# A change to a kernel

A Trainium2 kernel in Tile. Each change is traced through the code before it is run; then its result is given, and at the end why.

## The inputs

From the reference program:

~~~python
D_MODEL = 1024
BATCH = 1
SEQ = 1024
DEPTH = 1
POOL_WINDOWS = (2, 4, 8, 16)
POOL_WIDTH = D_MODEL // 2
POOL_GROUP = POOL_WIDTH // len(POOL_WINDOWS)
N_HEADS = 8
QK_NOPE = 64
QK_ROPE = 32
QK_HEAD = QK_NOPE + QK_ROPE
V_HEAD = 64
ATTN_WIDTH = N_HEADS * V_HEAD
Q_LORA = D_MODEL // 4
KV_LORA = D_MODEL // 8
MIX_WIDTH = POOL_WIDTH + ATTN_WIDTH
IN_SPLITS = (POOL_WIDTH, POOL_WIDTH, Q_LORA, KV_LORA, QK_ROPE, ATTN_WIDTH)
IN_WIDTH = sum(IN_SPLITS)
ROPE_THETA = 10000.0
Q_BLOCK = 128
EPS = 1e-6
kernel_name = "hybrid_pool_mla_adaln_encoder_layer"
_drawn_inputs = setup_inputs
def setup_inputs(seed: int = 0) -> dict:
    key = jax.random.key(seed)
    ks = jax.random.split(key, 20)
    L, D = DEPTH, D_MODEL
    nrm = lambda k, shape, fan: jax.random.normal(k, shape, jnp.float32) * fan ** -0.5
    gain = lambda k, shape: 1.0 + 0.05 * jax.random.normal(k, shape, jnp.float32)
    return {
        "x": jax.random.normal(ks[0], (BATCH, SEQ, D), jnp.float32),
        "c": jax.random.normal(ks[1], (BATCH, D), jnp.float32),
        "positions": jnp.tile(jnp.arange(SEQ, dtype=jnp.int32)[None, :], (BATCH, 1)),
        "ada_w": nrm(ks[2], (L, D, 3 * D), D) * 0.5,
        "ada_b": 0.02 * jax.random.normal(ks[3], (L, 3 * D), jnp.float32),
        "norm_g": gain(ks[4], (L, D)),
        "w_in": nrm(ks[5], (L, D, IN_WIDTH), D),
        "pool_w": nrm(ks[6], (L, len(POOL_WINDOWS), POOL_GROUP, POOL_GROUP), POOL_GROUP),
        "pool_scale": gain(ks[7], (L, POOL_WIDTH)),
        "g_q_lat": gain(ks[8], (L, Q_LORA)),
        "w_uq": nrm(ks[9], (L, Q_LORA, N_HEADS * QK_HEAD), Q_LORA),
        "g_kv_lat": gain(ks[10], (L, KV_LORA)),
        "w_ukv": nrm(ks[11], (L, KV_LORA, N_HEADS * (QK_NOPE + V_HEAD)), KV_LORA),
        "g_qnorm": gain(ks[12], (L, QK_HEAD)),
        "g_knorm": gain(ks[13], (L, QK_HEAD)),
        "w_out": nrm(ks[14], (L, MIX_WIDTH, D), MIX_WIDTH),
    }
def setup_inputs(seed=0):
    import zlib
    import numpy as np
    out = dict(_drawn_inputs(seed))
    spreads = {}
    factors = {'ada_b': 5.407,
     'norm_g': 5.913,
     'pool_scale': 8.0,
     'g_q_lat': 8.0,
     'w_uq': 4.902,
     'g_kv_lat': 8.0,
     'g_qnorm': 8.0,
     'g_knorm': 8.0}
    for name, (base, spread) in spreads.items():
        noise = np.random.default_rng([zlib.crc32(name.encode()), seed]).standard_normal(out[name].shape)
        drawn = base * np.exp(spread * noise) if base else spread * noise
        out[name] = __import__('jax').numpy.asarray(drawn.astype(out[name].dtype))
    for name, factor in factors.items():
        out[name] = (out[name] * factor).astype(out[name].dtype)
    return out
~~~

## The kernel

This version passes the check below.

~~~python
from contextlib import ExitStack
import concourse.bass as bass
import concourse.tile as tile
from concourse import mybir
from concourse._compat import with_exitstack
from concourse.masks import make_identity
F32 = mybir.dt.float32
F32R = mybir.dt.float32r
F16 = mybir.dt.float16
I32 = mybir.dt.int32
AF = mybir.ActivationFunctionType
ALU = mybir.AluOpType
AX = mybir.AxisListType
PSUM = bass.MemoryType.PSUM
P = 128
S = 1024
D = 1024
NK = 8
H = 8
LAT = 416
HD = 96
HW = 97
VW = 130
EPS = 1e-6
WINDOWS = (2, 4, 8, 16)
MAGIC = 12582912.0
TWO_PI_PARTS = (6.28125, 0.001934051513671875, 1.255422830581665e-06, 2.430839973754928e-10)
INV_2PI = 0.15915494309189535
GC = 384
XH = 6
XS = (0, 1)
YX = (1, 2)
SMK = 0
SQ = 512
TBK = 4
YS = (8, 9, 10, 11, 12, 13)
NF = 6
LAG = 6
RR = (2,)
RSP = (1, 2, 3, 4)
RSL = (1, 2, 3, 4)
AF0 = (1, 5)
AFL = (2, 6)
ON = (2, 2)
TS = (4, 6)
VH = (4, 5, 6, 7)
GTG = ("xl5", "xh6", "xl6", "xh7")
RT = ("xh4", "xl4", "xh5", "xh1")
LN2 = 0.6931471805599453
SM_AB, SM_NG, SM_GL, SM_PS, SM_INV, SM_EDGE, SM_N = 0, 24, 32, 35, 39, 55, 119
@with_exitstack
def body(ctx, tc, small, cond, xT, ada_sc, ada_sh, ada_gt, w_lat, w_fm, pool_w, w_uq, w_ukv, gains, pos, w_out, out):
    nc = tc.nc
    V, A, G, T, SY = nc.vector, nc.scalar, nc.gpsimd, nc.tensor, nc.sync
    def f32(ap):
        return ap.bitcast(F32)
    cp = ctx.enter_context(tc.tile_pool(name="const", bufs=1))
    wp = ctx.enter_context(tc.tile_pool(name="wring", bufs=2))
    xp = ctx.enter_context(tc.tile_pool(name="xsplit", bufs=1))
    def const(shape, name, dt=F32):
        return cp.tile(shape, dt, tag=name, name=name)
    sm = const([P, SM_N], "small")
    adab_s = sm[:, SM_AB:SM_AB + 24]
    ng_s = sm[:, SM_NG:SM_NG + 8]
    glat_s = sm[:, SM_GL:SM_GL + 3]
    ps_s = sm[:, SM_PS:SM_PS + 4]
    inv_s = sm[:, SM_INV:SM_INV + 16]
    edge_s = sm[:, SM_EDGE:SM_EDGE + 64]
    ident = const([P, P], "ident")
    make_identity(nc, ident)
    identr = const([P, P], "identr", F32R)
    V.tensor_copy(identr, ident)
    ones = const([P, P], "ones")
    V.memset(ones, 1.0)
    ebias = const([P, 1], "ebias")
    V.memset(ebias, 6.0 * LN2)
    ab1 = const([P, NK], "ab1")
    a_col = const([P, NK], "a_col")
    shift = const([P, NK], "shift")
    gate = const([P, NK], "gate")
    rstd = const([P, NK], "rstd")
    rb = const([P, S], "rb")
    bias_fm = const([P, 12], "bias_fm")
    vsc = const([P, 1], "vsc")
    ksc = const([P, 1], "ksc")
    esc = const([P, 1], "esc")
    nesc = const([P, 1], "nesc")
    xh = [xp.tile([P, S], F32R, tag=f"xh{k}", name=f"xh{k}") for k in range(NK)]
    xl = [xp.tile([P, S], F32R, tag=f"xl{k}", name=f"xl{k}") for k in range(NK)]
    def mod_col(dst, w, cb):
        V.scalar_tensor_tensor(w, w, 1.0, cb, ALU.mult, ALU.mult, accum_out=dst)
    def rsqrt0(y, v):
        V.tensor_scalar(y.bitcast(I32), v.bitcast(I32), 1, None, ALU.logical_shift_right)
        V.tensor_scalar(y.bitcast(I32), y.bitcast(I32), -1.0, 1597463007.0, ALU.mult, ALU.add)
    def rsqrt_(tmp, dst, ssq, n, d):
        v, t = tmp[:, 0, :n], tmp[:, 1, :n]
        V.tensor_scalar(v, ssq, 1.0 / d, EPS, ALU.mult, ALU.add)
        rsqrt0(dst, v)
        for _ in range(3):
            V.tensor_tensor(t, dst, dst, ALU.mult)
            V.scalar_tensor_tensor(t, t, -0.5, v, ALU.mult, ALU.mult)
            V.scalar_tensor_tensor(dst, t, 1.5, dst, ALU.add, ALU.mult)
    pre = ctx.enter_context(ExitStack())
    bank = pre.enter_context(tc.tile_pool(name="psB", bufs=7, space=PSUM))
    smallp = pre.enter_context(tc.tile_pool(name="psC", bufs=1, space=PSUM))
    def bk(name):
        return bank.tile([P, 512], F32, tag="b", name=name)
    def sbk(name):
        return smallp.tile([P, 512], F32, tag="sm", name=name)
    fm_ps = {}
    def fm_weights(i):
        raw = wp.tile([P, NK, P], F32, tag="raw", name=f"fraw{i}")
        SY.dma_start(raw, w_fm[i])
        hi = wp.tile([P, NK, P], F32R, tag="whi", name=f"whi{i}")
        lo = wp.tile([P, NK, P], F32R, tag="wlo", name=f"wlo{i}")
        for k in range(NK):
            ak = a_col[:, k:k + 1]
            A.activation(hi[:, k, :], raw[:, k, :], AF.Copy, scale=ak)
            V.scalar_tensor_tensor(lo[:, k, :], raw[:, k, :], ak, f32(hi[:, k, :]), ALU.mult, ALU.subtract)
        return raw, hi, lo
    def fm_bias(i, pb):
        G.tensor_tensor(pb, pb, shift.unsqueeze(2).broadcast_to([P, NK, P]), ALU.mult)
        for n in (4, 2, 1):
            G.tensor_tensor(pb[:, :n], pb[:, :n], pb[:, n:2 * n], ALU.add)
        psb = sbk(f"psb{i}")
        T.matmul(psb[:, 0:1], pb[:, 0, :], ones[:, 0:1], start=True, stop=True)
        V.tensor_copy(bias_fm[:, i:i + 1], psb[:, 0:1])
    def fm_mm(i, hi, lo, k0=0, k1=NK):
        if k0 == 0:
            fm_ps[i] = [bk(f"fps{i}_{n}") for n in range(2)]
        ps = fm_ps[i]
        for k in range(k0, k1):
            for j, (w, x_) in enumerate(((hi, xh), (hi, xl), (lo, xh))):
                for n in range(2):
                    T.matmul(ps[n], w[:, k, :], x_[k][:, n * 512:(n + 1) * 512],
                             start=(k == 0 and j == 0), stop=(k == NK - 1 and j == 2))
        return ps
    fm_w = {}
    def fm_tile(i):
        if i not in fm_w:
            fm_w[i] = fm_weights(i)
        raw, hi, lo = fm_w.pop(i)
        if i + 1 < 12:
            fm_w[i + 1] = fm_weights(i + 1)
        ps = fm_mm(i, hi, lo)
        fm_bias(i, raw)
        return ps
    tab = ctx.enter_context(ExitStack())
    tb = tab.enter_context(tc.tile_pool(name="tab", bufs=1, side="right"))
    TA = tb.tile([P, NK, 32], F32, tag="TA", name="TA")
    TB = tb.tile([P, NK, 32], F32, tag="TB", name="TB")
    krr = tb.tile([P, NK, 32], F32, tag="krr", name="krr")
    rqk = tb.tile([P, 2, NK, H], F32, tag="rqk", name="rqk")
    up = ctx.enter_context(ExitStack())
    mp = up.enter_context(tc.tile_pool(name="mid", bufs=1, side="right"))
    lat = mp.tile([P, NK, LAT], F32, tag="lat", name="lat")
    rlat = mp.tile([P, 2, NK], F32, tag="rlat", name="rlat")
    gn = rb[:, 704:896].rearrange("p (i c) -> p i c", i=2)
    ggk = mp.tile([P, 64], F32, tag="ggk", name="ggk")
    gqr, gkr = gn[:, 0, 64:], gn[:, 1, 64:]
    KA = krr
    KB = mp.tile([P, NK, 32], F32, tag="KB", name="KB")
    pos_i = mp.tile([P, NK], I32, tag="pos_i", name="pos_i")
    posf = mp.tile([P, NK], F32, tag="posf", name="posf")
    wu_tags = ("wuqh", "wuql", "wkvh", "wkvl")
    with ExitStack() as pa:
        ap = pa.enter_context(tc.tile_pool(name="pA", bufs=1))
        cb = ap.tile([P, D], F32, tag="cb", name="cb")
        SY.dma_start(sm, small)
        SY.dma_start(cb, cond)
        A.activation(cb, cb, AF.Silu)
        wlh = [ap.tile([P, LAT], F32R, tag=f"wlh{k}", name=f"wlh{k}") for k in range(NK)]
        wll = [ap.tile([P, LAT], F32R, tag=f"wll{k}", name=f"wll{k}") for k in range(NK)]
        wlr = [ap.tile([P, LAT], F32, tag=f"wlr{k}", name=f"wlr{k}") for k in range(NK)]
        sumsq = ap.tile([P, S], F32, tag="sumsq", name="sumsq")
        a_raw = ap.tile([P, NK], F32, tag="a_raw", name="a_raw")
        sh_raw = ap.tile([P, NK], F32, tag="sh_raw", name="sh_raw")
        NT1 = 7
        lps = [bk(f"lps{t}") for t in range(NT1)]
        def lat_mm(ps, t, k, passes=(0, 1, 2)):
            ts_ = slice(t * P, (t + 1) * P)
            for i in passes:
                l, r = ((xh, wlh), (xh, wll), (xl, wlh))[i]
                T.matmul(ps[:, :LAT], l[k][:, ts_], r[k], start=(k == 0 and i == 0),
                         stop=(k == NK - 1 and i == 2))
        ascs = []
        for k in range(NK):
            pool, tag = (wp, "raw") if k in (0, 1, 6, 7) else (mp, wu_tags[k - 2])
            ascs.append(pool.tile([P, D], F32, tag=tag, name=f"asc{k}"))
        def lat_prep(k):
            xr = ap.tile([P, S], F32, tag="xr", name=f"xr{k}", bufs=3)
            asc = ascs[k]
            SY.dma_start(asc, ada_sc[k])
            if k == 0:
                V.tensor_scalar(ab1, adab_s[:, 8:16], 1.0, None, ALU.add)
            SY.dma_start(xr, xT[k])
            SY.dma_start(wlr[k], w_lat[k])
            mod_col(a_raw[:, k:k + 1], asc, cb)
            V.tensor_scalar(a_col[:, k:k + 1], a_raw[:, k:k + 1], ab1[:, k:k + 1], ng_s[:, k:k + 1],
                            ALU.add, ALU.mult)
            A.activation(xh[k], xr, AF.Copy)
            G.tensor_tensor(xl[k], xr, f32(xh[k]), ALU.subtract)
            A.activation(wlh[k], wlr[k], AF.Copy, scale=a_col[:, k:k + 1])
            V.scalar_tensor_tensor(wll[k], wlr[k], a_col[:, k:k + 1], f32(wlh[k]), ALU.mult, ALU.subtract)
            return xr
        def lat_sq(k, xr):
            if k == 0:
                A.activation(sumsq, xr, AF.Square)
            else:
                sq = ap.tile([P, S], F32, tag="sq", name=f"sq{k}", bufs=2)
                A.activation(sq, xr, AF.Square)
                for eng, c_ in ((V, slice(0, SQ)), (G, slice(SQ, S))):
                    eng.tensor_tensor(sumsq[:, c_], sumsq[:, c_], sq[:, c_], ALU.add)
        def small_loads():
            SY.dma_start(gn, gains)
            SY.dma_start(pos_i, pos)
        def tables():
            V.tensor_tensor(ggk, gn[:, 0, 0:64], gn[:, 1, 0:64], ALU.mult)
            gm = rb[:, 512:704].rearrange("p (i c) -> p i c", i=3)
            p2 = ap.tile([P, 4], F32, tag="p2", name="p2")
            for i, g_ in enumerate((ggk, gqr, gkr)):
                n = g_.shape[1]
                V.scalar_tensor_tensor(gm[:, i, :n], g_, -1.0, g_, ALU.mult, ALU.max)
                V.tensor_reduce(p2[:, i:i + 1], gm[:, i, :n], AX.X, ALU.max)
            V.tensor_scalar(p2[:, 0:3], p2[:, 0:3], 1e-15, 1e15, ALU.max, ALU.min)
            V.tensor_scalar(p2[:, 0:3].bitcast(I32), p2[:, 0:3].bitcast(I32), 0x7F800000, None, ALU.bitwise_and)
            V.tensor_tensor(p2[:, 3:4], p2[:, 1:2], p2[:, 2:3], ALU.mult)
            V.tensor_tensor(p2[:, 3:4], p2[:, 3:4], p2[:, 0:1], ALU.max)
            V.tensor_scalar(esc, p2[:, 3:4], 1.0 / 1024.0, None, ALU.mult)
            V.tensor_scalar(nesc, p2[:, 3:4], -1.0 / 1024.0, None, ALU.mult)
            V.reciprocal(ksc, p2[:, 3:4])
            V.tensor_scalar(ksc, ksc, 8.0, None, ALU.mult)
            V.tensor_scalar(gkr, gkr, p2[:, 1:2], None, ALU.mult)
            V.reciprocal(p2[:, 1:2], p2[:, 1:2])
            V.tensor_scalar(gqr, gqr, p2[:, 1:2], None, ALU.mult)
            ang, kk, sn, cs = (rb[:, j * P:j * P + P].rearrange("p (t c) -> p t c", t=NK) for j in range(4))
            V.tensor_copy(posf, pos_i)
            V.tensor_tensor(ang, posf.unsqueeze(2).broadcast_to([P, NK, 16]),
                            inv_s.unsqueeze(1).broadcast_to([P, NK, 16]), ALU.mult)
            for m in (4096.0, 1.0):
                V.tensor_scalar(kk, ang, INV_2PI / m, MAGIC, ALU.mult, ALU.add)
                V.tensor_scalar(kk, kk, MAGIC, None, ALU.subtract)
                for part in TWO_PI_PARTS:
                    V.scalar_tensor_tensor(ang, kk, -part * m, ang, ALU.mult, ALU.add)
            V.tensor_scalar(ang, ang, 3.1415925, -3.1415925, ALU.min, ALU.max)
            V.scalar_tensor_tensor(kk, ang, -1.0, ang, ALU.mult, ALU.max)
            V.tensor_scalar(kk, kk, -1.0, 1.5707963267948966, ALU.mult, ALU.add)
            A.activation(sn, ang, AF.Sin)
            A.activation(cs, kk, AF.Sin)
            for ta, tb_, g in ((TA, TB, gqr), (KA, KB, gkr)):
                for hf in range(2):
                    c_ = slice(hf * 16, hf * 16 + 16)
                    gb = g[:, c_].unsqueeze(1).broadcast_to([P, NK, 16])
                    V.tensor_tensor(ta[:, :, c_], cs, gb, ALU.mult)
                    V.tensor_tensor(tb_[:, :, c_], sn, gb, ALU.mult)
        xrs = {0: lat_prep(0)}
        for k in range(NK):
            if k + 1 < NK:
                xrs[k + 1] = lat_prep(k + 1)
            for passes in ((0,), (1,), (2,)):
                for t in range(NT1):
                    lat_mm(lps[t], t, k, passes)
            lat_sq(k, xrs[k])
            if k == SMK:
                small_loads()
            if k == TBK:
                tables()
        for t in range(NT1):
            A.activation(lat[:, t, :], lps[t][:, :LAT], AF.Copy)
        fraw0, fhi0, flo0 = fm_weights(0)
        pst = sbk("pst")
        for t in range(NK):
            T.matmul(pst[:, t:t + 1], sumsq[:, t * P:(t + 1) * P], ones[:, 0:1], start=True, stop=True)
        rsqrt_(ap.tile([P, 2, NK], F32, tag="rx", name="rx"), rstd, pst[:, :NK], NK, D)
        lp7 = bk("lps7")
        for k in range(NK):
            lat_mm(lp7, 7, k)
        A.activation(lat[:, 7, :], lp7[:, :LAT], AF.Copy)
        for d in range(NK):
            if d < 4:
                ash = mp.tile([P, D], F32, tag=wu_tags[d], name=f"ash{d}")
            elif d < 7:
                ash = ap.tile([P, D], F32, tag="xr", name=f"ash{d}", bufs=3)
            else:
                ash = ap.tile([P, D], F32, tag="sq", name=f"ash{d}", bufs=2)
            SY.dma_start(ash, ada_sh[d])
            mod_col(sh_raw[:, d:d + 1], ash, cb)
        V.tensor_tensor(shift, sh_raw, adab_s[:, 0:8], ALU.add)
        fm_mm(0, fhi0, flo0, 0, 3)
        fm_mm(0, fhi0, flo0, 3, 5)
        for t in range(NK):
            dg = ap.tile([P, P], F32, tag="dg", name=f"dg{t}", bufs=3)
            V.tensor_scalar(dg, ident, rstd[:, t:t + 1], None, ALU.mult)
            if t % 4 == 0:
                pr = bk(f"pr{t}")
            T.matmul(pr[:, (t % 4) * P:(t % 4 + 1) * P], ones, dg, start=True, stop=True)
            if t % 4 == 3:
                A.activation(rb[:, (t - 3) * P:(t + 1) * P], pr, AF.Copy)
        fm_mm(0, fhi0, flo0, 5, 8)
        fm_w[1] = fm_weights(1)
        lacc = ap.tile([P, LAT], F32, tag="lacc", name="lacc")
        for k in range(NK):
            if k == 0:
                V.tensor_scalar(lacc, wlr[k], shift[:, 0:1], None, ALU.mult)
            else:
                V.scalar_tensor_tensor(lacc, wlr[k], shift[:, k:k + 1], lacc, ALU.mult, ALU.add)
        pbl = sbk("pbl")
        T.matmul(pbl[:, :LAT], ones, lacc, start=True, stop=True)
        lbias = lacc
        A.activation(lbias, pbl[:, :LAT], AF.Copy)
        lssq = const([P, 2, NK], "lssq")
        for t in range(NK):
            V.scalar_tensor_tensor(lat[:, t, :], lat[:, t, :], rstd[:, t:t + 1], lbias, ALU.mult, ALU.add)
            for j, (c0, c1) in enumerate(((0, 256), (256, 384))):
                jk = ap.tile([P, 256], F32, tag="ljk", name=f"ljk{t}{j}", bufs=2)
                A.activation(jk[:, :c1 - c0], lat[:, t, c0:c1], AF.Square, accum_out=lssq[:, j, t:t + 1])
        wuqh = mp.tile([P, 2, 768], F32R, tag="wuqh", name="wuqh")
        wuql = mp.tile([P, 2, 768], F32R, tag="wuql", name="wuql")
        wkvh = mp.tile([P, 1024], F32R, tag="wkvh", name="wkvh")
        wkvl = mp.tile([P, 1024], F32R, tag="wkvl", name="wkvl")
        for k in range(2):
            uqr = ap.tile([P, 768], F32, tag="xr", name=f"uqr{k}", bufs=3)
            SY.dma_start(uqr, w_uq[:, k, :])
            A.activation(wuqh[:, k, :], uqr, AF.Copy, scale=glat_s[:, k:k + 1])
            V.scalar_tensor_tensor(wuql[:, k, :], uqr, glat_s[:, k:k + 1], f32(wuqh[:, k, :]),
                                   ALU.mult, ALU.subtract)
        ukr = ap.tile([P, 1024], F32, tag="xr", name="ukr", bufs=3)
        SY.dma_start(ukr, w_ukv)
        A.activation(wkvh, ukr, AF.Copy, scale=glat_s[:, 2:3])
        V.scalar_tensor_tensor(wkvl, ukr, glat_s[:, 2:3], f32(wkvh), ALU.mult, ALU.subtract)
        rsqrt_(cp.tile([P, 2, NK], F32, tag="rq", name="rq"), rlat[:, 0, :], lssq[:, 0, :], NK, 256)
        rsqrt_(cp.tile([P, 2, NK], F32, tag="rk", name="rk"), rlat[:, 1, :], lssq[:, 1, :], NK, 128)
        sqv = ap.tile([P, 512], F32, tag="sq", name="sqv", bufs=2)
        A.activation(sqv, ukr[:, 512:], AF.Square, scale=glat_s[:, 2:3])
        pv = sbk("pv")
        T.matmul(pv, ones, sqv, start=True, stop=True)
        vmx = const([P, 1], "vmx")
        V.tensor_reduce(vmx, pv, AX.X, ALU.max)
        V.tensor_scalar(vmx, vmx, float(P), 1e-30, ALU.mult, ALU.max)
        vbits = const([P, 1], "vbits")
        rsqrt0(vbits, vmx)
        V.tensor_scalar(vbits.bitcast(I32), vbits.bitcast(I32), 0x7F800000, None, ALU.bitwise_and)
        V.tensor_scalar(vsc, vbits, 4096.0, None, ALU.mult)
        fm_bias(0, fraw0)
    qp = ctx.enter_context(tc.tile_pool(name="qkv", bufs=1, reuse_waits="tile"))
    QT = qp.tile([P, NK, H, HD], F32, tag="QT", name="QT")
    KT = qp.tile([P, NK, H, HD], F32, tag="KT", name="KT")
    VT = qp.tile([P, NK, H, VW], F16, tag="VT", name="VT")
    G.memset(VT[:, :, :, 64:65], 1.0)
    yp = [qp.tile([P, S], F32, tag="yp0", name="yp0")]
    upl = up.enter_context(tc.tile_pool(name="pU", bufs=1, side="right"))
    ssq = upl.tile([P, 2, NK, H], F32, tag="ssq", name="ssq")
    kr2 = upl.tile([P, NK], F32, tag="kr2", name="kr2")
    rkv = upl.tile([P, NK], F32, tag="rkv", name="rkv")
    V.tensor_scalar(rkv, rlat[:, 1, :], vsc, None, ALU.mult)
    def rope_key():
        V.tensor_tensor(KA, lat[:, :, 384:416], KA, ALU.mult)
        V.tensor_tensor(KB, lat[:, :, 384:416], KB, ALU.mult)
        V.tensor_tensor(krr[:, :, 0:16], KA[:, :, 0:16], KB[:, :, 16:32], ALU.subtract)
        V.tensor_tensor(krr[:, :, 16:32], KA[:, :, 16:32], KB[:, :, 0:16], ALU.add)
    def rb_mul(dst, ps):
        for n in range(2):
            V.tensor_tensor(dst[:, n * 512:(n + 1) * 512], ps[n], rb[:, n * 512:(n + 1) * 512], ALU.mult)
    def up_tr(t):
        pt = sbk(f"pt{t}")
        for j in range(3):
            T.transpose(pt[:, j * P:(j + 1) * P], lat[:, t, j * P:(j + 1) * P], ident)
        lth = upl.tile([P, 3, P], F32R, tag="lth", name=f"lth{t}", bufs=2)
        ltl = upl.tile([P, 3, P], F32R, tag="ltl", name=f"ltl{t}", bufs=2)
        p3 = pt[:, :384].rearrange("p (j c) -> p j c", j=3)
        A.activation(lth, p3, AF.Copy)
        V.tensor_tensor(ltl, p3, f32(lth), ALU.subtract)
        return lth, ltl
    def up_tok(t, lth, ltl):
        rq = rlat[:, 0, t:t + 1]
        rk = rlat[:, 1, t:t + 1]
        for n in range(2):
            pq = bk(f"pq{t}{n}")
            i = 0
            for j in range(2):
                for l, r in ((lth, wuqh), (lth, wuql), (ltl, wuqh)):
                    T.matmul(pq[:, :384], l[:, j, :], r[:, j, n * 384:(n + 1) * 384], start=(i == 0), stop=(i == 5))
                    i += 1
            pqv = pq[:, :384].rearrange("p (h d) -> p h d", h=4)
            A.activation(QT[:, t, n * 4:n * 4 + 4, :], pqv, AF.Copy, scale=rq)
            A.activation(pqv, pqv, AF.Square, scale=rq)
            V.tensor_reduce(ssq[:, 0, t, n * 4:n * 4 + 4], pqv, AX.X, ALU.add)
        pkv = []
        for n in range(2):
            pk = bk(f"pk{t}{n}")
            for i, (l, r) in enumerate(((lth, wkvh), (lth, wkvl), (ltl, wkvh))):
                T.matmul(pk, l[:, 2, :], r[:, n * 512:(n + 1) * 512], start=(i == 0), stop=(i == 2))
            pkv.append(pk.rearrange("p (h d) -> p h d", h=H))
        V.scalar_tensor_tensor(KT[:, t, :, 0:64], pkv[0], rk, ggk.unsqueeze(1).broadcast_to([P, H, 64]),
                               ALU.mult, ALU.mult)
        A.activation(pkv[0], pkv[0], AF.Square, scale=rk)
        V.tensor_reduce(ssq[:, 1, t, :], pkv[0], AX.X, ALU.add)
        A.activation(VT[:, t, :, 0:64], pkv[1], AF.Copy, scale=rkv[:, t:t + 1])
        V.scalar_tensor_tensor(VT[:, t, :, 65:129], pkv[1], rkv[:, t:t + 1], VT[:, t, :, 0:64],
                               ALU.mult, ALU.subtract)
        jk = upl.tile([P, 32], F32, tag="jk", name=f"jk{t}", bufs=2)
        A.activation(jk, lat[:, t, 384:416], AF.Square, accum_out=kr2[:, t:t + 1])
    def up_norm():
        V.tensor_tensor(ssq[:, 1], ssq[:, 1], kr2.unsqueeze(2).broadcast_to([P, NK, H]), ALU.add)
        tmp = upl.tile([P, 2, P], F32, tag="lth", name="rh", bufs=2)
        rsqrt_(tmp, rqk.rearrange("p a t h -> p (a t h)"), ssq.rearrange("p a t h -> p (a t h)"), 2 * NK * H, 96)
        V.tensor_scalar(rqk[:, 0], rqk[:, 0], 128.0 * HD ** -0.5, None, ALU.mult)
        V.tensor_scalar(rqk[:, 1], rqk[:, 1], ksc, None, ALU.mult)
    rb_mul(yp[0], fm_ps[0])
    raw, hi, lo = fm_w.pop(1)
    fm_mm(1, hi, lo, 0, 5)
    lt = up_tr(0)
    fm_mm(1, hi, lo, 5, 8)
    fm_bias(1, raw)
    for t in range(NK):
        if t == 2:
            fm_w[2] = fm_weights(2)
        nxt = up_tr(t + 1) if t + 1 < NK else None
        up_tok(t, *lt)
        lt = nxt
    A.activation(yp[0], yp[0], AF.Silu, bias=bias_fm[:, 0:1])
    rope_key()
    up_norm()
    up.close()
    gp = ctx.enter_context(tc.tile_pool(name="gates", bufs=1, reuse_waits="tile"))
    yp += [gp.tile([P, S], F32, tag=f"yp{i}", name=f"yp{i}") for i in range(1, 4)]
    dpx = ctx.enter_context(ExitStack())
    dp = dpx.enter_context(tc.tile_pool(name="pD", bufs=1, side="right", reuse_waits="tile"))
    def pool_sums(gi, ps):
        w = WINDOWS[gi]
        u = dp.tile([P, S + 16], F32, tag="t0", name=f"u{gi}")
        G.memset(u[:, 0:8], 0.0)
        G.memset(u[:, S + 8:], 0.0)
        uc = u[:, 8:S + 8]
        rb_mul(uc, ps)
        A.activation(uc, uc, AF.Identity, bias=bias_fm[:, 2 * gi + 1:2 * gi + 2])
        s_ = gp.tile([P, S + 16], F32, tag="gT0", name=f"s{gi}_0")
        G.tensor_tensor(s_[:, 1:S + 15], u[:, 0:S + 14], u[:, 1:S + 15], ALU.add)
        lo_, m = 1, 1
        for lev in range(gi):
            n_ = gp.tile([P, S + 16], F32, tag=f"gT{1 - lev % 2}", name=f"s{gi}_{lev + 1}")
            l2, h2 = lo_ + m, S + 16 - lo_ - m
            G.tensor_tensor(n_[:, l2:h2], s_[:, l2 - m:h2 - m], s_[:, l2 + m:h2 + m], ALU.add)
            s_, lo_, m = n_, l2, m * 2
        hw = w // 2
        V.tensor_tensor(s_[:, 8:8 + hw], s_[:, 8:8 + hw], edge_s[:, gi * 16:gi * 16 + hw], ALU.mult)
        V.tensor_tensor(s_[:, S + 8 - hw:S + 8], s_[:, S + 8 - hw:S + 8],
                        edge_s[:, gi * 16 + 8:gi * 16 + 8 + hw], ALU.mult)
        sc = s_[:, 8:S + 8]
        V.scalar_tensor_tensor(sc, sc, 1.0 / w, uc, ALU.mult, ALU.subtract)
        dh = gp.tile([P, S], F32R, tag="gT2", name=f"dh{gi}")
        dl = gp.tile([P, S], F32R, tag="gT3", name=f"dl{gi}")
        A.activation(dh, sc, AF.Copy)
        V.tensor_tensor(dl, sc, f32(dh), ALU.subtract)
        return dh, dl
    def pool_map(gi, dh, dl):
        pwr = dp.tile([P, P], F32, tag="pwr", name=f"pwr{gi}")
        SY.dma_start(pwr, pool_w[gi])
        pwh = dp.tile([P, P], F32R, tag="pwh", name=f"pwh{gi}")
        pwl = dp.tile([P, P], F32R, tag="pwl", name=f"pwl{gi}")
        V.tensor_copy(pwh, pwr)
        V.tensor_tensor(pwl, pwr, f32(pwh), ALU.subtract)
        sg = yp[gi]
        for n in range(2):
            c_ = slice(n * 512, (n + 1) * 512)
            pp = bk(f"pps{gi}{n}")
            for j, (w_, d_) in enumerate(((pwh, dh), (pwh, dl), (pwl, dh))):
                T.matmul(pp, w_, d_[:, c_], start=(j == 0), stop=(j == 2))
            V.scalar_tensor_tensor(sg[:, c_], pp, ps_s[:, gi:gi + 1], sg[:, c_], ALU.mult, ALU.mult)
    def up_tail(t):
        V.tensor_tensor(QT[:, t], QT[:, t], rqk[:, 0, t, :].unsqueeze(2).broadcast_to([P, H, HD]), ALU.mult)
        V.tensor_tensor(KT[:, t, :, 0:64], KT[:, t, :, 0:64],
                        rqk[:, 1, t, :].unsqueeze(2).broadcast_to([P, H, 64]), ALU.mult)
        V.tensor_tensor(KT[:, t, :, 64:], krr[:, t, :].unsqueeze(1).broadcast_to([P, H, 32]),
                        rqk[:, 1, t, :].unsqueeze(2).broadcast_to([P, H, 32]), ALU.mult)
        ra = dp.tile([P, H, 32], F32, tag="ra", name=f"ra{t}")
        rbt = dp.tile([P, H, 32], F32, tag="rbt", name=f"rbt{t}")
        V.tensor_tensor(ra, QT[:, t, :, 64:], TA[:, t, :].unsqueeze(1).broadcast_to([P, H, 32]), ALU.mult)
        V.tensor_tensor(rbt, QT[:, t, :, 64:], TB[:, t, :].unsqueeze(1).broadcast_to([P, H, 32]), ALU.mult)
        V.tensor_tensor(QT[:, t, :, 64:80], ra[:, :, 0:16], rbt[:, :, 16:32], ALU.subtract)
        V.tensor_tensor(QT[:, t, :, 80:96], ra[:, :, 16:32], rbt[:, :, 0:16], ALU.add)
    pend = None
    for gi in range(4):
        if gi == 0:
            up_tail(0)
        else:
            rb_mul(yp[gi], fm_tile(2 * gi))
            A.activation(yp[gi], yp[gi], AF.Silu, bias=bias_fm[:, 2 * gi:2 * gi + 1])
        ps = fm_tile(2 * gi + 1) if gi else fm_ps[1]
        if pend is not None:
            pool_map(*pend)
        pend = (gi, *pool_sums(gi, ps))
        if gi:
            up_tail(2 * gi - 1)
            up_tail(2 * gi)
    up_tail(7)
    gT = [None] * 4
    def gate_tile(i, ps):
        gT[i] = gp.tile([P, S], F32, tag=f"gT{i}", name=f"gT{i}")
        rb_mul(gT[i], ps)
        A.activation(gT[i], gT[i], AF.Silu, bias=bias_fm[:, 8 + i:9 + i])
    gate_tile(0, fm_tile(8))
    ps = fm_tile(9)
    pool_map(*pend)
    gate_tile(1, ps)
    dpx.close()
    tab.close()
    dpx = ctx.enter_context(ExitStack())
    dp = dpx.enter_context(tc.tile_pool(name="pD2", bufs=1, side="right", reuse_waits="tile"))
    ep = ctx.enter_context(tc.tile_pool(name="pE", bufs=2, reuse_waits="tile"))
    qs, ks = {}, {}
    srcs = {}
    def src_init(b, tiles):
        srcs[b] = tiles
        for w in range(2):
            V.memset(tiles[w][:, :, :, 0:1], 0.0)
            V.memset(tiles[w][:, :, :, HW:], 0.0)
        V.memset(tiles[1][:, 0, :, 0:1], 1.0)
    def conv_hi(h, w, t0=0, t1=NK):
        V.tensor_copy(srcs[h % 2][w][:, 0, t0:t1, 1:HW], (QT, KT)[w][:, t0:t1, h, :])
    def conv_lo(h, w, eng, t0=0, t1=NK):
        s_ = srcs[h % 2][w]
        eng.tensor_tensor(s_[:, 1, t0:t1, 1:HW], (QT, KT)[w][:, t0:t1, h, :], s_[:, 0, t0:t1, 1:HW], ALU.subtract)
    def turn(h, w):
        if w == 0 and h > 1:
            G.memset(srcs[h % 2][0][:, 0, 0:4, 0:1], 0.0)
        if h == 0:
            d_ = (dp.tile([P, 2, S], F16, tag="t2", name="q0") if w == 0 else
                  dp.tile([P, 2, S], F16, tag="t3", name="k0"))
        else:
            d_ = xp.tile([P, 2, S], F16, tag=f"x{'hl'[w]}{h % 3}", name=f"{'qk'[w]}{h}")
        SY.dma_start_transpose(d_.rearrange("p a (t c) -> p (a t) c", c=P),
                               srcs[h % 2][w].rearrange("p a t c -> p (a t c)"))
        (qs, ks)[w][h] = (d_[:, 0], d_[:, 1])
    mx0 = ep.tile([P, 4, 2], F32, tag="mx", name="mx0")
    def first_max(qt, n):
        ps = bk(f"rs0{qt}{n}")
        T.matmul(ps, qs[0][0][:HW, qt * P:(qt + 1) * P], ks[0][0][:HW, n * 512:(n + 1) * 512],
                 start=True, stop=True)
        V.tensor_reduce(mx0[:, qt, n:n + 1], ps, AX.X, ALU.max)
    def prep_max(h, qt):
        ps = rsp.tile([P, 2, 512], F32, tag="r", name=f"rs{h}{qt}")
        for n in range(2):
            T.matmul(ps[:, n], qs[h][0][:HW, qt * P:(qt + 1) * P], ks[h][0][:HW, n * 512:(n + 1) * 512],
                     start=True, stop=True)
        s_ = srcs[h % 2][0]
        V.tensor_reduce(s_[:, 0, qt, 0:1], ps, AX.XY, ALU.max, negate=True)
        if qt == 3:
            SY.dma_start_transpose(qs[h][0][:, 0:512].rearrange("p (t c) -> p t c", c=P),
                                   s_[:, 0, 0:4, :].rearrange("p t c -> p (t c)"))
    def first_row():
        nm = ep.tile([P, 4], F32R, tag="nm", name="nm0")
        V.tensor_reduce(nm, mx0, AX.X, ALU.max, negate=True)
        ps = bk("row0")
        for i in range(4):
            T.matmul(ps[0:1, i * P:(i + 1) * P], nm[:, i:i + 1], identr, start=True, stop=True)
        A.activation(qs[0][0][0:1, 0:512], ps[0:1, :], AF.Copy)
    src_init(0, [dp.tile([P, 2, NK, P], F16, tag=f"t{w}", name=f"src0{w}") for w in range(2)])
    for w in (1, 0):
        conv_hi(0, w)
        conv_lo(0, w, V)
        turn(0, w)
    gate_tile(2, fm_tile(10))
    raw, hi, lo = fm_w.pop(11)
    for j in range(8):
        ps = fm_mm(11, hi, lo, j, j + 1)
        if 2 <= j < 6:
            first_max(j - 2, 0)
            first_max(j - 2, 1)
        if j == 4:
            src_init(1, [xp.tile([P, 2, NK, P], F16, tag=f"x{a}3", name=f"src1{a}") for a in "hl"])
            for w in (1, 0):
                conv_hi(1, w)
                conv_lo(1, w, G)
                turn(1, w)
        if j == 6:
            first_row()
    fm_bias(11, raw)
    gT[3] = gp.tile([P, S], F32, tag="gT3", name="gT3")
    rb_mul(gT[3], ps)
    pre.close()
    ctx.enter_context(tc.manual_schedule())
    stp = ctx.enter_context(tc.tile_pool(name="psS", bufs=2, space=PSUM, reuse_waits="tile"))
    avp = ctx.enter_context(tc.tile_pool(name="psV", bufs=1, space=PSUM, reuse_waits="tile"))
    rsp = ctx.enter_context(tc.tile_pool(name="psR", bufs=1, space=PSUM, reuse_waits="tile"))
    jobs = [(h, st_ // 4, st_ % 4) for h in range(H) for st_ in range(8)]
    stt, pfs, pas, pts, bps = {}, {}, {}, {}, {}
    rings = {"a": [0, (xp, "xl5"), (xp, "xh6"), (xp, "xl6"), (xp, "xh7"), (wp, "whi")],
             "t": [0, (wp, "wlo"), (wp, "wlo"), (dp, "t2"), (dp, "t3")]}
    def a_tile(r, shape, name):
        ring = rings[r]
        pool, tag = ring[1 + ring[0] % (len(ring) - 1)]
        ring[0] += 1
        return pool.tile(shape, F16, tag=tag, name=name)
    def scores(i, n):
        h, hf, j = jobs[i]
        if n == 0:
            pool, tag = (rsp, "r") if hf and j in RR else (stp, "st")
            stt[i] = pool.tile([P, 2, 512], F32, tag=tag, name=f"st{h}{hf}{j}")
        qh_, ql_ = qs[h]
        kh_, kl_ = ks[h]
        if hf == 0:
            kt = j * 2 + n
            for a, (l, r) in enumerate(((kh_, qh_), (kh_, ql_), (kl_, qh_))):
                T.matmul(stt[i][:, n], l[:HW, kt * P:(kt + 1) * P], r[:HW, 0:512], start=(a == 0), stop=(a == 2))
            return
        qt = 4 + j
        for a, (l, r) in enumerate(((qh_, kh_), (qh_, kl_), (ql_, kh_))):
            T.matmul(stt[i][:, n], l[:HW, qt * P:(qt + 1) * P], r[:HW, n * 512:(n + 1) * 512],
                     start=(a == 0), stop=(a == 2))
        if n:
            bps[i] = ep.tile([P, 1], F32, tag="bp", name=f"bp{h}{j}")
            V.tensor_reduce(bps[i], stt[i], AX.XY, ALU.max)
            V.tensor_scalar(bps[i], bps[i], nesc, 6.0 * LN2, ALU.mult, ALU.add)
    def expo(i):
        h, hf, j = jobs[i]
        pfs[i] = xp.tile([P, 2, 512], F32, tag=("xh4", "xl4", "xh5")[i % 3], name=f"p{h}{hf}{j}")
        A.activation(pfs[i], stt.pop(i), AF.Exp, bias=bps.pop(i) if hf else ebias, scale=esc)
    def p_hi(i):
        h, hf, j = jobs[i]
        pas[i] = a_tile("a", [P, 2, 2, 512], f"ph{h}{hf}{j}")
        c_ = slice(0, GC if i % 8 in VH else 512)
        A.activation(pas[i][:, 0, :, c_], pfs[i][:, :, c_], AF.Copy)
    def p_lo(i, eng, c_):
        eng.tensor_tensor(pas[i][:, 1, :, c_], pfs[i][:, :, c_], pas[i][:, 0, :, c_], ALU.subtract)
    def p_turn(i):
        h, hf, j = jobs[i]
        if hf:
            pts[i] = a_tile("t", [P, 2 * NK, P], f"pt{h}{j}")
            SY.dma_start_transpose(pts[i], pas.pop(i).rearrange("p a n c -> p (a n c)"))
    avt = {}
    opair = {}
    def attend(i, n):
        h, hf, j = jobs[i]
        if j == 0 and n == 0:
            avt[0] = avp.tile([P, 2, 512], F32, tag="av", name=f"av{h}{hf}")
        def acc(qt, kt, hi, lo):
            o_ = avt[0][:, qt // 2, (qt % 2) * 256:(qt % 2) * 256 + 129]
            T.matmul(o_, hi, VT[:, kt, h, 0:129], start=kt == 0 and qt % 2 == 0, stop=False, skip_group_check=True)
            T.matmul(o_[:, 0:65], lo, VT[:, kt, h, 0:65], start=False, stop=kt == NK - 1, skip_group_check=True)
        if hf == 0:
            for qt in range(4):
                c_ = slice(qt * P, (qt + 1) * P)
                acc(qt, j * 2 + n, pas[i][:, 0, n, c_], pas[i][:, 1, n, c_])
            if n:
                pas.pop(i)
        else:
            for kt in range(4 * n, 4 * n + 4):
                acc(j, kt, pts[i][:, kt], pts[i][:, NK + kt])
    ovs = {}
    def out_copy(i):
        h, hf, _ = jobs[i]
        a4 = avt[0].rearrange("p b (i c) -> p (b i) c", i=2)
        ov = ovs[h, hf] = rb[:, hf * 512:hf * 512 + 260].rearrange("p (i c) -> p i c", i=4)
        A.activation(ov, a4[:, :, 64:129], AF.Copy)
        V.tensor_tensor(ov[:, :, 1:], a4[:, :, 0:64], ov[:, :, 1:], ALU.add)
    def out_norm(i):
        h, hf, _ = jobs[i]
        ov = ovs.pop((h, hf))
        rec = ep.tile([P, 4, 1], F32, tag="rec", name=f"rec{h}{hf}")
        V.tensor_scalar(rec, ov[:, :, 0:1], vsc, None, ALU.mult)
        V.reciprocal(rec, rec)
        if h % 2 == 0 and hf == 0:
            opair[0] = xp.tile([P, 2, 4, P], F32, tag="xl7", name=f"op{h}")
        V.tensor_tensor(opair[0][:, hf, :, (h % 2) * 64:(h % 2) * 64 + 64], ov[:, :, 1:],
                        rec.broadcast_to([P, 4, 64]), ALU.mult)
    last = []
    def out_tr(h, hfs, pt):
        for hf in hfs:
            for j in range(4):
                T.transpose(pt[:, hf, j * P:(j + 1) * P], opair[0][:, hf, j, :], ident)
        c_ = slice(hfs[0] * 512, hfs[-1] * 512 + 512)
        pv = pt[:, hfs[0]:hfs[-1] + 1].rearrange("p b c -> p (b c)")
        if h < H - 1:
            V.tensor_tensor(gT[h // 2][:, c_], pv, gT[h // 2][:, c_], ALU.mult)
        else:
            if not last:
                last.append(dp.tile([P, S], F32, tag="t0", name="ylast"))
            V.tensor_copy(last[0][:, c_], pv)
    yh, yl = [None] * NK, [None] * NK
    yq, yk = [], []
    def y_split(k, halves=(0, 1), parts=(0, 1)):
        if not yq:
            yq.append(qp.tile([P, 6, S], F32R, tag="QT", name="yq"))
            yk.append(qp.tile([P, 6, S], F32R, tag="KT", name="yk"))
        if 0 in halves and 0 in parts and k < 6:
            t_, j = (yq, yk)[k // 3][0], 2 * (k % 3)
            yh[k], yl[k] = t_[:, j], t_[:, j + 1]
        elif 0 in halves and 0 in parts:
            pool, th, tl = ((xp, "xh0", "xl0"), (dp, "t1", "t2"))[k - 6]
            yh[k] = pool.tile([P, S], F32R, tag=th, name=f"yh{k}")
            yl[k] = pool.tile([P, S], F32R, tag=tl, name=f"yl{k}")
        y = (yp + gT)[k]
        c_ = slice(halves[0] * 512, halves[-1] * 512 + 512)
        if 0 in parts:
            A.activation(yh[k][:, c_], y[:, c_], AF.Copy)
        if 1 in parts:
            V.tensor_tensor(yl[k][:, c_], y[:, c_], f32(yh[k][:, c_]), ALU.subtract)
    ow = {}
    def out_load(d):
        raw = wp.tile([P, NK, P], F32, tag="raw", name=f"oraw{d}")
        SY.dma_start(raw, w_out[d])
        ow[d] = [raw]
    def out_split(d, halves=(0, 1), parts=(0, 1), eng=V):
        if 0 in halves and 0 in parts:
            for m, tag in enumerate(("whi", "wlo")):
                ow[d].append(xp.tile([P, NK, P], F32R, tag=f"x{'hl'[m]}{d + 2}", name=f"o{tag}{d}") if d < 2 else
                             wp.tile([P, NK, P], F32R, tag=tag, name=f"o{tag}{d}"))
        raw, hi, lo = ow[d]
        c_ = slice(halves[0] * 4, halves[-1] * 4 + 4)
        if 0 in parts:
            A.activation(hi[:, c_], raw[:, c_], AF.Copy)
        if 1 in parts:
            eng.tensor_tensor(lo[:, c_], raw[:, c_], f32(hi[:, c_]), ALU.subtract)
    gc = {}
    def gate_cols(d):
        agt = xp.tile([P, D], F32, tag=GTG[d % 4], name=f"agt{d}")
        SY.dma_start(agt, ada_gt[d])
        gc[d] = agt
    extra = {}
    XE = G
    def at(h, step, f, *a):
        extra.setdefault((h, step), []).append((f, a))
    at(4, 0, out_load, 0)
    at(4, 0, out_load, 1)
    for n in range(2):
        for part in range(2):
            for d in range(2):
                at(XH + d, XS[part] + 4 * n, out_split, d, (n,), (part,), XE)
            at(6 + n, YX[part] + 4 - 4 * n, y_split, 0, (n,), (part,))
    xr, ps = {}, {}
    def res_load(d):
        xr[d] = xp.tile([P, S], F32, tag=RT[d % 4], name=f"xres{d}")
        SY.dma_start(xr[d], xT[d])
    def new(d):
        pool, tag = (stp, "st") if d % 3 else (rsp, "r")
        t_ = pool.tile([P, 2, 512], F32, tag=tag, name=f"ops{d}")
        ps[d] = [t_[:, 0], t_[:, 1]]
    def fill(d, k0, k1, ns=(0, 1)):
        hi, lo = ow[d][1:]
        for k in range(k0, k1):
            for j, (w_, y_) in enumerate(((hi, yh), (hi, yl), (lo, yh))):
                for n in ns:
                    T.matmul(ps[d][n], w_[:, k, :], y_[k][:, n * 512:(n + 1) * 512],
                             start=(k == 0 and j == 0), stop=(k == NK - 1 and j == 2))
    def out_end(d, n):
        c_ = slice(n * 512, n * 512 + 512)
        V.scalar_tensor_tensor(xr[d][:, c_], ps[d][n], gate[:, d:d + 1], xr[d][:, c_], ALU.mult, ALU.add)
        if d == NK - 1:
            SY.dma_start(out[d][:, c_], xr[d][:, c_])
        elif n:
            SY.dma_start(out[d], xr[d])
    at(7, 8, new, 0)
    for k in range(NF):
        at(7, 8 + k, fill, 0, k, k + 1)
    for k in range(1, 7):
        at(7, YS[k - 1], y_split, k)
    for i in range(len(jobs) + LAG + 1):
        live = i < len(jobs)
        h, step = i // 8, i % 8
        a_ = i - LAG
        av_ok = 0 <= a_ < len(jobs)
        rsu = RSP.index(step) if live and h + 1 < H and step in RSP else None
        e_ = i - 1 if 0 <= i - 1 < len(jobs) else None
        if 0 <= i - 3 < len(jobs):
            if (i - 3) % 8 in VH:
                V.tensor_copy(pas[i - 3][:, 0, :, GC:], pfs[i - 3][:, :, GC:])
            p_lo(i - 3, V, slice(GC, 512))
            pfs.pop(i - 3)
            p_turn(i - 3)
        if av_ok and step in AF0:
            attend(a_, 0)
            attend(a_, 1)
            if jobs[a_][2] == 3:
                out_copy(a_)
        if live:
            scores(i, 0)
        if rsu is not None and step not in RSL:
            prep_max(h + 1, rsu)
        if live and h + 2 < H and step < 4:
            c_ = (1 - step // 2, step % 2 * 4, step % 2 * 4 + 4)
            conv_hi(h + 2, *c_)
            conv_lo(h + 2, c_[0], G, *c_[1:])
        if live and h + 2 < H and step in TS:
            turn(h + 2, 1 - TS.index(step))
        for hf in range(2):
            for n_ in (a_ - ON[hf],) if live else range(a_ - ON[hf], a_):
                if 0 <= n_ < len(jobs) and jobs[n_][1:] == (hf, 3) and jobs[n_][:2] in ovs:
                    out_norm(n_)
        if e_ is not None and jobs[e_][1] == 0:
            expo(e_)
        if 0 <= i - 2 < len(jobs):
            p_hi(i - 2)
            p_lo(i - 2, G, slice(0, GC))
        if e_ is not None and jobs[e_][1]:
            expo(e_)
        if av_ok and step not in AF0 + AFL:
            attend(a_, 0)
        if live:
            scores(i, 1)
        if av_ok and step in AFL:
            attend(a_, 0)
        if rsu is not None and step in RSL:
            prep_max(h + 1, rsu)
        if av_ok and step not in AF0:
            attend(a_, 1)
            if jobs[a_][2] == 3:
                out_copy(a_)
        if live and step == 0 and h in (3, 5, 7):
            out_tr(h - 2, (0, 1), rsp.tile([P, 2, 512], F32, tag="r", name=f"yt{h}"))
        if i == 68:
            out_tr(H - 1, (0,), stp.tile([P, 2, 512], F32, tag="st", name="yt8"))
        for f, a in extra.pop((min(h, H - 1), i - 8 * min(h, H - 1)), []):
            f(*a)
    assert not extra
    fill(0, NF, 7)
    out_tr(H - 1, (1,), avp.tile([P, 2, 512], F32, tag="av", name="ytl"))
    A.activation(gT[3], gT[3], AF.Silu, bias=bias_fm[:, 11:12])
    cb2 = dp.tile([P, D], F32, tag="t3", name="cb2")
    SY.dma_start(cb2, cond)
    A.activation(cb2, cb2, AF.Silu)
    V.tensor_tensor(gT[3], last[0], gT[3], ALU.mult)
    y_split(7)
    for d in range(2):
        res_load(d)
    out_load(2)
    for d in range(4):
        gate_cols(d)
    new(1)
    fill(1, 0, 4)
    fill(0, 7, 8)
    for d in range(NK):
        mod_col(gate[:, d:d + 1], gc.pop(d), cb2)
        if d + 4 < NK:
            gate_cols(d + 4)
        if d == 3:
            out_split(2)
    V.tensor_tensor(gate, gate, adab_s[:, 16:24], ALU.add)
    fill(1, 4, 8)
    for d in range(2, NK):
        if d + 1 < NK:
            out_load(d + 1)
        res_load(d)
        new(d)
        if d == 2:
            fill(2, 0, 8)
            for n in range(2):
                out_end(0, n)
            out_split(3)
            for n in range(2):
                out_end(1, n)
                out_end(2, n)
            continue
        for ns in ((0,), (1,)) if d == NK - 1 else ((0, 1),):
            fill(d, 0, 8, ns)
        if d + 1 < NK:
            out_split(d + 1)
        for n in range(2):
            out_end(d, n)
_INV = [1.0, 0.5623413324356079, 0.3162277638912201, 0.17782793939113617, 0.10000000149011612,
        0.05623413249850273, 0.03162277489900589, 0.017782794311642647, 0.009999999776482582,
        0.005623413249850273, 0.003162277629598975, 0.0017782794311642647, 0.0010000000474974513,
        0.000562341301701963, 0.0003162277571391314, 0.00017782794020604342]
def _layout(x, c, positions, ada_w, ada_b, norm_g, w_in, pool_w, pool_scale, g_q_lat, w_uq,
            g_kv_lat, w_ukv, g_qnorm, g_knorm, w_out):
    import numpy as np
    def cols(v):
        return v.reshape(-1, P).T
    w = w_in[0]
    aw = ada_w[0]
    fm = []
    for g in range(4):
        fm += [512 + g * P, g * P]
    fm += [1440 + i * P for i in range(4)]
    ukv = w_ukv[0].reshape(P, H, 2, 64).transpose(0, 2, 1, 3).reshape(P, 1024)
    edge = np.ones((4, 16), np.float32)
    for g, win in enumerate(WINDOWS):
        for i in range(win // 2):
            edge[g, i] = win / (i + win // 2)
            edge[g, 8 + i] = win / (win - i)
    small = [cols(ada_b[0]), cols(norm_g[0]), cols(g_q_lat[0]), cols(g_kv_lat[0]), cols(pool_scale[0]),
             np.broadcast_to(np.array(_INV, np.float32), (P, 16)),
             np.broadcast_to(edge.reshape(1, 64), (P, 64))]
    a = dict(
        small=np.concatenate(small, axis=1),
        cond=np.broadcast_to(c, (P, D)),
        xT=x[0].T.reshape(NK, P, S),
        ada_sc=aw[:, D:2 * D].T.reshape(NK, P, D),
        ada_sh=aw[:, :D].T.reshape(NK, P, D),
        ada_gt=aw[:, 2 * D:].T.reshape(NK, P, D),
        w_lat=w[:, 1024:1440].reshape(NK, P, LAT),
        w_fm=np.stack([w[:, o:o + P].reshape(NK, P, P).transpose(1, 0, 2) for o in fm]),
        pool_w=pool_w[0],
        w_uq=w_uq[0].reshape(2, P, 768).transpose(1, 0, 2),
        w_ukv=ukv,
        gains=np.broadcast_to(np.stack([g_qnorm[0], g_knorm[0]]), (P, 2, HD)),
        pos=positions[0].reshape(NK, P).T,
        w_out=w_out[0].reshape(NK, P, NK, P).transpose(2, 1, 0, 3),
    )
    return {k: np.ascontiguousarray(v) for k, v in a.items()}
def kernel(**inputs):
    import numpy as _np
    import concourse.bacc as _bacc
    import concourse.tile as _tile
    from concourse.bass_utils import run_bass_kernel_spmd as _run
    arrays = _layout(**{k: _np.asarray(v) for k, v in inputs.items()})
    nc = _bacc.Bacc("TRN2", target_bir_lowering=False, num_devices=1)
    feed, args = {}, []
    for name, a in arrays.items():
        feed[f"in_{name}"] = a
        args.append(nc.dram_tensor(f"in_{name}", a.shape, mybir.dt.from_np(a.dtype), kind="ExternalInput").ap())
    args.append(nc.dram_tensor("out_0_dram", (NK, P, S), F32, kind="ExternalOutput").ap())
    with _tile.TileContext(nc) as tc:
        body(tc, *args)
    r = _run(nc, [feed], core_ids=[0])
    return r.results[0]["out_0_dram"].reshape(D, S).T.reshape(1, S, D)
~~~

## The check

Each version is built for the chip and then run in the instruction-level simulator with its race detector on. The run must end, and the outputs must be finite and agree with the reference within bounds. A version can fail by a data race, a semaphore race, a deadlock, NaN or inf, wrong values, a read of memory that it has not written, or a refusal by the build. The simulator fills memory that was never written with NaN and refuses most reads of bytes that still belong to an earlier tile. Tile gives a tile its slot at its first write; tiles of one tag take their slots in the order in which the code first writes them, while other ready work may be reordered; a deadlock over slots is found when the kernel is built. The race detector takes semaphore waits and drains, with what follows from them, as order. Queue order serves between TensorE's matmuls and transposes, except in the row-tile case below; on another engine it does not order a compute instruction's write after an earlier compute instruction's read, whatever the distance. It also counts as data races, when nothing orders them, two engines on one PSUM bank and 32-partition quadrant, reads included; two matmuls from different row tiles of one tiling mode into one bank and quadrant; and two Pool instructions in which different Q7 cores both read or both write the same 16 partitions, the cores being counted from each operand's start partition. A wait on an engine's compute instruction covers its earlier compute instructions. Most reads of SBUF or PSUM bytes last written under another tensor's name are refused, padding included.

## Change 1, to the kernel above

~~~diff
--- before.py
+++ after.py
@@ -26,7 +26,8 @@
 MAGIC = 12582912.0
 TWO_PI_PARTS = (6.28125, 0.001934051513671875, 1.255422830581665e-06, 2.430839973754928e-10)
 INV_2PI = 0.15915494309189535
-GC = 384
+GC = (384, 384, 384, 384, 448, 448, 448, 448)
+HC = (512, 512, 512, 512, 416, 416, 416, 416)
 XH = 6
 XS = (0, 1)
 YX = (1, 2)
@@ -43,7 +44,6 @@
 AFL = (2, 6)
 ON = (2, 2)
 TS = (4, 6)
-VH = (4, 5, 6, 7)
 GTG = ("xl5", "xh6", "xl6", "xh7")
 RT = ("xh4", "xl4", "xh5", "xh1")
 LN2 = 0.6931471805599453
@@ -619,8 +619,12 @@
     def p_hi(i):
         h, hf, j = jobs[i]
         pas[i] = a_tile("a", [P, 2, 2, 512], f"ph{h}{hf}{j}")
-        c_ = slice(0, GC if i % 8 in VH else 512)
+        c_ = slice(0, HC[i % 8])
         A.activation(pas[i][:, 0, :, c_], pfs[i][:, :, c_], AF.Copy)
+    def hi_v(i, early):
+        c_ = HC[i % 8]
+        if c_ < 512 and early == (c_ < GC[i % 8]):
+            V.tensor_copy(pas[i][:, 0, :, c_:], pfs[i][:, :, c_:])
     def p_lo(i, eng, c_):
         eng.tensor_tensor(pas[i][:, 1, :, c_], pfs[i][:, :, c_], pas[i][:, 0, :, c_], ALU.subtract)
     def p_turn(i):
@@ -763,9 +767,8 @@
         rsu = RSP.index(step) if live and h + 1 < H and step in RSP else None
         e_ = i - 1 if 0 <= i - 1 < len(jobs) else None
         if 0 <= i - 3 < len(jobs):
-            if (i - 3) % 8 in VH:
-                V.tensor_copy(pas[i - 3][:, 0, :, GC:], pfs[i - 3][:, :, GC:])
-            p_lo(i - 3, V, slice(GC, 512))
+            hi_v(i - 3, 0)
+            p_lo(i - 3, V, slice(GC[(i - 3) % 8], 512))
             pfs.pop(i - 3)
             p_turn(i - 3)
         if av_ok and step in AF0:
@@ -791,7 +794,8 @@
             expo(e_)
         if 0 <= i - 2 < len(jobs):
             p_hi(i - 2)
-            p_lo(i - 2, G, slice(0, GC))
+            hi_v(i - 2, 1)
+            p_lo(i - 2, G, slice(0, GC[(i - 2) % 8]))
         if e_ is not None and jobs[e_][1]:
             expo(e_)
         if av_ok and step not in AF0 + AFL:
~~~

### Trace

1. Hunks in order.
   - Constants: `GC` becomes an 8-tuple, 384 for entries 0-3 and 448 for entries 4-7. `HC` is new, 512 for entries 0-3 and 416 for entries 4-7.
   - `VH` is removed.
   - `p_hi` now writes columns `slice(0, HC[i % 8])` of `pas[i][:, 0]` on ScalarE. A new `hi_v(i, early)` copies columns `HC:512` on VectorE.
   - Head of the job loop: the inline copy for job i-3 becomes `hi_v(i - 3, 0)`, and the VectorE `p_lo` starts at `GC[(i - 3) % 8]`.
   - Middle of the loop: `hi_v(i - 2, 1)` is added between `p_hi(i - 2)` and the GpSimd `p_lo`, whose end becomes `GC[(i - 2) % 8]`.
   - Buffers touched: the "a" ring tiles `pas` (`xl5`, `xh6`, `xl6`, `xh7`, `whi`) and reads of `pfs` (`xh4`, `xl4`, `xh5`). No PSUM tile, shape or tag changes.

2. Names. Could a stale scalar use of `GC` or a use of `VH` remain? In the printed kernel `GC` appears in `p_hi`, in the inline copy and in the two `p_lo` calls, and `VH` in `p_hi` and in the inline `if`. All of these were rewritten. `HC` is distinct from `HD`, `HW` and `H`. Inside `hi_v` the name `c_` is a local integer. No leftover name exists.

3. Which branch of `hi_v` runs? For i%8 in 0-3, `c_` is 512, so `c_ < 512` is false and neither call emits anything. For i%8 in 4-7, `c_` is 416 and `c_ < GC` is 416 < 448, True. With `early` 1, `1 == True` holds and the copy is issued. With `early` 0, `0 == True` is false. So each second-half job gets exactly one copy, in iteration job+2.

4. Coverage of `pas[i]`, shape [128, 2, 2, 512].
   - Job 0: ScalarE writes hi 0:512, GpSimd writes lo 0:384, VectorE writes lo 384:512.
   - Job 4: ScalarE writes hi 0:416, VectorE writes hi 416:512, GpSimd writes lo 0:448, VectorE writes lo 448:512.
   - Job 63 (entry 7) is the same as job 4, in iterations 65 and 66, which the loop of 71 iterations reaches.

   No column is left unwritten before `p_turn` or `attend` reads it.

5. The GpSimd `p_lo` on job 4 reads hi 0:448, of which 416:448 now comes from VectorE. In the code order this is `p_hi(i - 2)`, `hi_v(i - 2, 1)`, then `p_lo(i - 2, G, ...)`, so the write is traced before the read. The dependency tracker sees the overlap 416:448 and gives GpSimd a wait on VectorE beside the one on ScalarE. Had the copy remained in iteration job+3, these 32 columns would have been read too early; the `early` flag is what moves it.

6. The VectorE `p_lo` in iteration job+3 reads hi 448:512, written by the VectorE copy one iteration earlier. The Trainium skill warns that the flush after a VectorE operation does not make a same-engine read-after-write safe. It is a tracked dependency on one tile, and generated semaphores cover it; the old kernel's copy and `p_lo` had the same kind of pair back to back.

7. Is `pfs` ready when the copy runs? `expo(e_)` with `e_ = i - 1` writes `pfs[i-1]` in iteration i, so job 4 gets its exponentials in iteration 5 and the copy is in iteration 6. The `pfs.pop(i - 3)` follows in iteration 7. The next user of the same tag is job 7, whose `expo` is in iteration 8, after the last read of job 4 in iteration 7. The lifetime is not extended.

8. Slot reuse for the earlier write is the delicate place. `hi_v` writes hi 416:512, disjoint from ScalarE's 0:416, so no read or overlap ties it to `p_hi`. Ring "a" has five entries, so job 5 reuses `xl5`, held by job 0. Job 0 is read by TensorE in `attend(0, ...)` in iteration 6, where step 6 is in `AFL`, after `scores(6, 1)`. The job 5 copy is in iteration 7, before `scores(7, 1)`. VectorE's last wait on TensorE through a score reduction is therefore on `scores(6, 1)`, which does not cover job 0's last matmuls. In the old order the copy was in iteration 8, after the reduction of `scores(7, 1)`.

9. Would that be a race? Only if the generated waits covered just the first writer of a reused slot. Tile tracks the releases of a slot against all accessors of the former tile and generates semaphores for each instruction that writes the new one, so the copy gets its own wait on TensorE if VectorE's observed tick is behind. The line that fixes the order is `pas[i] = a_tile("a", ...)`, which makes `pas[i]` a distinct tile of a tagged pool, with the copy addressed through that tile. The code that emits the wait is not printed; nothing printed disables it, since `manual_schedule` concerns order.

10. Deadlock? `hi_v(i - 2, 1)` in the VectorE queue waits for `expo(i - 2)` (iteration i-1), and for the former holder's readers: `attend(i - 7)` in iteration i-1, or the transpose of `p_turn(i - 7)` in iteration i-4. The `expo` needs `bps`, from VectorE in iteration i-2. For job 5 all of these are iterations 6, 6 and 5. Every wait points back in code order, and VectorE work later in the iteration (the `scores(i, 1)` reduction, `prep_max`) is not needed by any of them. No cycle forms.

11. Operand rules. The copy is fp32 SBUF to fp16 SBUF, one input, [128, 2, 96], starting at partition 0 and element aligned. GpSimd reads and writes SBUF only, all 128 partitions from 0, so its cores keep the same partition mapping. Rounding the hi part on VectorE instead of ScalarE is harmless, because lo is the difference from the hi actually stored.

12. Weighing. Coverage, lifetime, order and operands all close. The riskiest access is the earlier VectorE write into a freshly reused ring slot (steps 8-9), which rests on Tile's waits for that tile; a data race there is the only plausible failure. The forecast is that the version passes.

Verdict before the run: it passes the check (chance of passing: 86 in 100).

### Result

The version passed the check.

## Why change 1 passed

A near version read memory that it had not written, or went out of bounds:

~~~text
RuntimeError: Attempt to read data for sbuf tensor ph010_2457 (id: 295) accessed memory that's potentially conflicting with
  - whi10_2029 (line 114, id: 261)
~~~

From that version to this one:

~~~diff
--- before.py
+++ after.py
@@ -28,5 +28,5 @@
 INV_2PI = 0.15915494309189535
 GC = (384, 384, 384, 384, 448, 448, 448, 448)
-HC = (512, 512, 512, 512, 384, 384, 384, 384)
+HC = (512, 512, 512, 512, 416, 416, 416, 416)
 XH = 6
 XS = (0, 1)
@@ -622,4 +622,8 @@
         c_ = slice(0, HC[i % 8])
         A.activation(pas[i][:, 0, :, c_], pfs[i][:, :, c_], AF.Copy)
+    def hi_v(i, early):
+        c_ = HC[i % 8]
+        if c_ < 512 and early == (c_ < GC[i % 8]):
+            V.tensor_copy(pas[i][:, 0, :, c_:], pfs[i][:, :, c_:])
     def p_lo(i, eng, c_):
         eng.tensor_tensor(pas[i][:, 1, :, c_], pfs[i][:, :, c_], pas[i][:, 0, :, c_], ALU.subtract)
@@ -764,7 +768,5 @@
         e_ = i - 1 if 0 <= i - 1 < len(jobs) else None
         if 0 <= i - 3 < len(jobs):
-            c_ = HC[(i - 3) % 8]
-            if c_ < 512:
-                V.tensor_copy(pas[i - 3][:, 0, :, c_:], pfs[i - 3][:, :, c_:])
+            hi_v(i - 3, 0)
             p_lo(i - 3, V, slice(GC[(i - 3) % 8], 512))
             pfs.pop(i - 3)
@@ -793,4 +795,5 @@
         if 0 <= i - 2 < len(jobs):
             p_hi(i - 2)
+            hi_v(i - 2, 1)
             p_lo(i - 2, G, slice(0, GC[(i - 2) % 8]))
         if e_ is not None and jobs[e_][1]:
~~~

The easiest place to break is GpSimd's low-part subtraction for second-half jobs. `p_lo(i - 2, G, slice(0, GC[(i - 2) % 8]))` now reads hi columns 0:448, but ScalarE's `p_hi` writes only 0:416. Columns 416:448 come from VectorE. They are written in time because `hi_v(i - 2, 1)` stands between `p_hi(i - 2)` and that subtraction: `early == (c_ < GC[i % 8])` is true for 416 < 448.

The near version had `HC` at 384 for those jobs and copied 384:512 only at the head of the next iteration, under `if c_ < 512`. In code order GpSimd therefore read 384:448 first. Its message names `ph010`, which is job 4, the first second-half job and fifth user of the "a" ring. That job takes the `whi` entry, and the bytes still belonged to `whi10`. The engine is not named in the message; in the printed code GpSimd's subtraction is the only read of columns 384:448 that stands before the copy that writes them. Moving the width to 416 alone would still leave 32 columns late (not run).

The deciding rule is the check's own: most reads of bytes that still belong to an earlier tile are refused, GpSimd's subtraction here among them. Tile's dependencies follow traced order, so a later write cannot serve an earlier read.

In the kernel before the change `GC` was, for second-half jobs, both the ScalarE and the GpSimd boundary, so GpSimd read only what ScalarE wrote.

On a chip. No chip run of this version is shown, and a pass in the simulator leaves that open.

The trace in hindsight. Steps 3 to 5 decided it, and step 5 foresaw the near version's fault: with the copy left in job+3 the overlap is read too early, 32 columns here and 64 in the near version.

Step 10 is false in part: "the former holder's readers: `attend(i - 7)`". That holds for the four `xp` entries. Every fifth job takes `whi` from `wp`, which has `bufs=2`, so its former holder is ten jobs back, i - 12, or for jobs 4 and 9 a weight tile from before the loop such as `whi10`. Those readers are older still, so the conclusion stands.

Step 9 rested on Tile's unprinted wait generation and on a guess about `manual_schedule`. The pass settles both, and step 10's deadlock doubt, for the simulator only.

To carry over. When a tile's columns are divided between engines and the boundaries of the first and second stage are set separately, check for each boundary pair that the second stage's reads are covered by writes standing earlier in the code, and not one pipeline iteration later.
